# A change to a kernel

A Trainium2 kernel in Tile. Each change is traced through the code before it is run; then its result is given, and at the end why.

## The inputs

From the reference program:

~~~python
D_MODEL = 1024
BATCH = 1
SEQ = 1024
DEPTH = 1
DEC_BATCH = 1
DEC_SEQ = 32
PAST_LEN = 512
CHUNK = 64
N_META = 16
Q_BLOCK = 128
SB_HEADS = 8
SB_HEAD_DIM = 64
SB_WIDTH = SB_HEADS * SB_HEAD_DIM
HG_HEADS = 4
HG_HEAD_DIM = 128
HG_WIDTH = HG_HEADS * HG_HEAD_DIM
D_FF = 2816
EPS = 1e-6
IN_SPLITS = [SB_WIDTH, SB_WIDTH, SB_WIDTH, HG_WIDTH, HG_WIDTH, HG_WIDTH, HG_WIDTH, D_MODEL, D_MODEL]
N_IN = sum(IN_SPLITS)
kernel_name = 'streaming_stickbreak_hgrn2_macaron'
_drawn_inputs = setup_inputs
def setup_inputs(seed: int = 0) -> dict:
    key = jax.random.key(seed)
    ks = jax.random.split(key, 32)
    nrm = lambda k, s, sc: jax.random.normal(k, s, jnp.float32) * sc
    gain = lambda k, s: 1.0 + 0.02 * jax.random.normal(k, s, jnp.float32)
    L_cache = N_META + PAST_LEN
    return {
        'x_prompt': nrm(ks[0], (BATCH, SEQ, D_MODEL), 1.0),
        'x_sample': nrm(ks[1], (DEC_BATCH, DEC_SEQ, D_MODEL), 1.0),
        'cache_sb_k': nrm(ks[2], (DEPTH, DEC_BATCH, L_cache, SB_HEADS, SB_HEAD_DIM), 1.0),
        'cache_sb_v': nrm(ks[3], (DEPTH, DEC_BATCH, L_cache, SB_HEADS, SB_HEAD_DIM), 1.0),
        'state_hgrn': nrm(ks[4], (DEPTH, DEC_BATCH, HG_HEADS, HG_HEAD_DIM, HG_HEAD_DIM), 0.5),
        'meta_tokens': nrm(ks[5], (N_META, D_MODEL), 1.0),
        'ffn1_norm': gain(ks[6], (DEPTH, D_MODEL)),
        'ffn1_w_gate': nrm(ks[7], (DEPTH, D_MODEL, D_FF), D_MODEL ** -0.5),
        'ffn1_w_up': nrm(ks[8], (DEPTH, D_MODEL, D_FF), D_MODEL ** -0.5),
        'ffn1_w_down': nrm(ks[9], (DEPTH, D_FF, D_MODEL), D_FF ** -0.5),
        'mix_norm': gain(ks[10], (DEPTH, D_MODEL)),
        'w_in': nrm(ks[11], (DEPTH, D_MODEL, N_IN), D_MODEL ** -0.5),
        'b_gate': nrm(ks[12], (DEPTH, 2 * D_MODEL), 0.02),
        'hg_lb_logits': nrm(ks[13], (DEPTH + 1, HG_WIDTH), 0.1),
        'hg_out_norm': gain(ks[14], (DEPTH, HG_WIDTH)),
        'w_branch_a': nrm(ks[15], (DEPTH, SB_WIDTH, D_MODEL), SB_WIDTH ** -0.5),
        'w_branch_b': nrm(ks[16], (DEPTH, HG_WIDTH, D_MODEL), HG_WIDTH ** -0.5),
        'w_out': nrm(ks[17], (DEPTH, D_MODEL, D_MODEL), D_MODEL ** -0.5),
        'ffn2_norm': gain(ks[18], (DEPTH, D_MODEL)),
        'ffn2_w_gate': nrm(ks[19], (DEPTH, D_MODEL, D_FF), D_MODEL ** -0.5),
        'ffn2_w_up': nrm(ks[20], (DEPTH, D_MODEL, D_FF), D_MODEL ** -0.5),
        'ffn2_w_down': nrm(ks[21], (DEPTH, D_FF, D_MODEL), D_FF ** -0.5),
        'final_norm': gain(ks[22], (D_MODEL,)),
    }
def setup_inputs(seed=0):
    import zlib
    import numpy as np
    out = dict(_drawn_inputs(seed))
    spreads = {}
    factors = {'ffn1_norm': 5.47,
     'b_gate': 22.554,
     'hg_out_norm': 64.0,
     'ffn2_norm': 8.0,
     'final_norm': 7.965,
     'cache_sb_k': 8.0,
     'cache_sb_v': 6.738}
    for name, (base, spread) in spreads.items():
        noise = np.random.default_rng([zlib.crc32(name.encode()), seed]).standard_normal(out[name].shape)
        drawn = base * np.exp(spread * noise) if base else spread * noise
        out[name] = __import__('jax').numpy.asarray(drawn.astype(out[name].dtype))
    for name, factor in factors.items():
        out[name] = (out[name] * factor).astype(out[name].dtype)
    return out
~~~

## The kernel

This version passes the check below. Parts that the changes do not touch are left out, as marked.

~~~python
from contextlib import ExitStack
import numpy as np
import concourse.bass as bass
import concourse.tile as tile
from concourse import mybir
from concourse._compat import with_exitstack
F32 = mybir.dt.float32
F32R = mybir.dt.float32r
BF16 = mybir.dt.bfloat16
AF = mybir.ActivationFunctionType
ALU = mybir.AluOpType
AX = mybir.AxisListType
P = 128
D = 1024
KC = D // P
N_META = 16
SEQ = 1024
NS = 32
T = N_META + SEQ + NS
SAMP0 = N_META + SEQ
TT = ((0, 400), (400, 384), (784, 288))
TD = ((16, 384), (400, 384), (784, 288))
TW = 400
# ... lines 24 to 30 stand in the diff
HD = 64
HG = 4
L_CACHE = 528
EPS = 1e-6
NEG = -1.0e30
COL_QA, COL_KA, COL_VA, COL_ZF, COL_IH, COL_QH, COL_G, COL_GA, COL_GB = (
    0, 512, 1024, 1536, 2048, 2560, 3072, 3584, 4608)
BL = 32
GW = 384
LEVELS = (64, 32, 16, 8, 4, 2, 1)
NF = len(LEVELS) - 1
def _constants():
    ident = np.eye(P, dtype=np.float32)
# ... lines 44 to 49 left out
    for L in LEVELS[2:]:
        same = (s[:, None] // (2 * L)) == (s[None, :] // (2 * L))
        left = (s[:, None] // L) % 2 == 0
        right = (s[None, :] // L) % 2 == 1
        masks.append((same & left & right).astype(np.float32))
    masks.append(np.eye(BL, dtype=np.float32))
# ... lines 56 to 58 left out
C_ID, C_ON, C_CA, C_SM, C_HG, C_END = 0, 128, 256, 384, 416, 416 + NF * BL
BANKS = {"mm": 2, "z": 4, "tr": 1, "o": 1}
def rev(ap):
    last = ap.ap[-1]
# ... lines 63 to 65 left out
def tile_encoder_step(ctx, tc, x_prompt, x_sample, cache_k, cache_v, state_hgrn, meta_tokens,
# ... lines 67 to 71 left out
    V, A, G = nc.vector, nc.scalar, nc.gpsimd
    class InOrder:
        on, last = False, None
        def queue(self, made):
            if self.on:
                if self.last is not None:
                    tc.add_manual_dep(made.ins, self.last.name, order, reason="order")
                self.last = made.ins
            return made
        def matmul(self, *args, **more):
            return self.queue(nc.tensor.matmul(*args, **more))
        def transpose(self, *args, **more):
            return self.queue(nc.tensor.transpose(*args, **more))
    PE = InOrder()
    table = {"set": None, "used": []}
    order = mybir.DependencyInfo(mybir.DependencyClass.NoSync, mybir.DependencyReason.DATA)
    def functions(name):
        load = A.preload_act_table_set(name).ins
        for i in table["used"]:
            tc.add_manual_dep(load, i.name, order, reason="table")
        table["set"], table["used"], table["name"] = load, [], name
    def act(out, in_, func, **more):
        i = A.activation(out, in_, func, **more).ins
        tc.add_manual_dep(i, table["set"].name, order, reason="table")
# ... lines 96 to 109 stand in the diff
    ident = cst[:, C_ID:C_ID + P]
    causal = cst2[:, :P]
    smask = cst2[:, C_SM - C_CA:C_SM - C_CA + NS]
    hmask = cst2[:, C_HG - C_CA:C_HG - C_CA + NF * BL]
    ones = cst[:, C_ON:C_ON + P]
    gains = base.tile([P, 3, KC], F32, name="gains")
    nc.gpsimd.dma_start(gains[:, 0, :], ffn1_norm[0].rearrange("(k p) -> p k", p=P))
    identb = base.tile([P, P], BF16, name="identb")
    causalb = base.tile([P, P], BF16, name="causalb")
    epsb = base.tile([P, 1], F32, name="epsb")
    V.memset(epsb, EPS)
    oneb = base.tile([P, 1], F32, name="oneb")
    V.memset(oneb, 1.0)
    functions("natural_log_exp_and_others")
    class Wide:
        def __init__(self, tag, dt):
            self.tiles = [base.tile([P, KC, max(n, SLOTS[j] * QW // 2)], dt, tag=f"{tag}{j}", name=f"{tag}{j}")
                          for j, (_, n) in enumerate(TT)]
        def __getitem__(self, key):
            p, k, s = key
            for tile_, (t0, n) in zip(self.tiles, TT):
# ... lines 131 to 133 left out
    big = Wide
    def weights(parts, own=None):
        raw = wp.tile([P, D], F32, tag="raw", name="raw", bufs=2)
        n = 0
        for src, k in parts:
            m = src.shape[-1]
            dst = raw[:, n:n + k * m]
            if k > 1:
                nc.sync.dma_start(dst.rearrange("p (k m) -> p k m", k=k),
                                  src.rearrange("(k p) m -> p k m", p=P))
            else:
                nc.sync.dma_start(dst, src)
            n += k * m
        if own is None:
            hi = wp.tile([P, D], F32R, tag="whi", name="whi")
            lo = wp.tile([P, D], F32R, tag="wlo", name="wlo")
        else:
            hi, lo = own()
        A.activation(hi, raw, AF.Copy)
        V.tensor_tensor(lo, raw, hi.bitcast(F32), op=ALU.subtract)
        return hi, lo
    mark = [None]
    def products(ps, n, terms):
        last = len(terms) - 1
        for j, (wh, wl, xh, xl) in enumerate(terms):
            PE.matmul(ps[:, :n], wh, xh, start=(j == 0), stop=False)
            PE.matmul(ps[:, :n], wh, xl, start=False, stop=False)
            mark[0] = PE.matmul(ps[:, :n], wl, xh, start=False, stop=(j == last)).ins
    def ktile(w, k):
        return w[:, k * P:(k + 1) * P]
    def split(dst_h, dst_l, src):
        A.activation(dst_h, src, AF.Copy)
        V.tensor_tensor(dst_l, src, dst_h.bitcast(F32), op=ALU.subtract)
    width = [TW]
    homes = {"junk": ("ms", 1), "diag": ("ys", 1)}
    def temp(pool, tag, bufs=2):
        tag, bufs = homes.get(tag, (tag, bufs))
        return pool.tile([P, width[0]], F32, tag=tag, name=f"t_{tag}", bufs=bufs)
    def normalise(pool, srcs, xh, xl, j, R, t0, n):
        s = slice(t0, t0 + n)
        for k in range(KC):
            g = gains[:, j, k:k + 1]
            A.activation(xh[:, k, s], srcs[k], AF.Copy, scale=g)
            V.scalar_tensor_tensor(xl[:, k, s], srcs[k], g, xh[:, k, s].bitcast(F32),
                                   op0=ALU.mult, op1=ALU.subtract)
        tots = []
        for first, last, eng in ((0, 5, G), (5, KC, V)):
            tot = temp(pool, "tot")
            A.activation(tot[:, :n], srcs[first], AF.Square)
            for k in range(first + 1, last):
                sq = temp(pool, "sq")
                A.activation(sq[:, :n], srcs[k], AF.Square)
                eng.tensor_tensor(tot[:, :n], tot[:, :n], sq[:, :n], op=ALU.add)
            tots.append(tot)
        def finish():
            ps = bank(rotate=True)
            PE.matmul(ps[:, :n], ones, tots[0][:, :n], start=True, stop=False)
            PE.matmul(ps[:, :n], ones, tots[1][:, :n], start=False, stop=True)
            scale_rows(pool, ps, R, t0, n)
        waiting.append(finish)
    waiting = []
    def finish_one():
        while waiting:
            waiting.pop(0)()
    def scale_rows(pool, ps, R, t0, n, eng=G):
        s = slice(t0, t0 + n)
        ms = pool.tile([P, width[0]], F32, tag="ms", name="ms", bufs=1)[:, :n]
        y = pool.tile([P, width[0]], F32, tag="ys", name="ys", bufs=1)[:, :n]
        A.activation(ms, ps[:, :n], AF.Identity, scale=1.0 / D, bias=epsb)
        act(y, ms, AF.Ln)
        act(y, y, AF.Exp, scale=-0.5)
        eng.tensor_tensor(ms, ms, y, op=ALU.mult)
        eng.tensor_tensor(ms, ms, y, op=ALU.mult)
        eng.tensor_scalar(ms, ms, -0.5, 1.5, op0=ALU.mult, op1=ALU.add)
        eng.tensor_tensor(R[:, s], y, ms, op=ALU.mult)
    def chunks(acc, t0, n):
        return [acc[:, k, t0:t0 + n] for k in range(KC)]
    def silu(out, in_):
        if table["name"] != "silu_and_others":
            functions("silu_and_others")
        act(out, in_, AF.Silu)
    x1_dram = dram.tile([P, KC, T], F32, name="x1_dram")
# ... lines 216 to 222 stand in the diff
    def constants():
        nc.sync.dma_start(cst2, const[:, C_CA:])
        for j, g in ((1, mix_norm), (2, ffn2_norm)):
            nc.sync.dma_start(gains[:, j, :], g[0].rearrange("(k p) -> p k", p=P))
        nc.sync.dma_start(bg, b_gate[0].rearrange("(k p) -> p k", p=P))
        nc.sync.dma_start(hgn, hg_out_norm[0].rearrange("(k p) -> p k", p=P))
        for l in range(2):
            nc.sync.dma_start(lg[:, l, :], hg_lb_logits[l].rearrange("(k p) -> p k", p=P))
    def slots(tag, j, dt, n=None, qw=QW):
        n = SLOTS[j] if n is None else n
        return base.tile([P, n, 4, qw], dt, tag=f"{tag}{j}", name=f"{tag}{j}s")
    def product(ps, w, x, first):
        wh, wl = w
        xh, xl = x
        n = xh.shape[-1]
        for k in range(4):
            for j, (a, b) in enumerate(((wh, xh), (wh, xl), (wl, xh))):
# ... lines 240 to 256 stand in the diff
            qw, where = self.qw, self.where
            gw = self.ahead.pop(c) if c in self.ahead else self.block(self.w_gate, c)
            uw = self.block(self.w_up, c)
            g = self.tile("g", [P, T])
            for q in range(4):
                before(q)
                b, th = divmod(q, 2)
                pss = []
                for wh, wl in (gw, uw):
                    ps = bank(rotate=True)
                    for kh in range(2):
                        ks = slice(kh * 512, (kh + 1) * 512)
                        product(ps, (wh[:, ks], wl[:, ks]), self.B[kh, th, b], kh == 0)
                    pss.append(ps)
# ... lines 271 to 277 stand in the diff
            h = wp.tile([P, D], F32R, tag="whi", name="whi")
            l = wp.tile([P, D], F32R, tag="wlo", name="wlo")
            split(h[:, :n], l[:, :n], raw)
            return [(h[:, x:x + 512], l[:, x:x + 512]) for x in range(0, n, 512)]
        def unit(self, w, i, gs, gate):
            qw, where, hilo, X = self.qw, self.where, self.hilo, self.X
            raws = []
            for x in range(2):
                raw = self.tile("raw2", [P, D]) if x else wp.tile([P, D], F32, tag="raw", name="raw", bufs=2)
                c = 2 * i + x
                nc.sync.dma_start(raw.rearrange("p (k m) -> p k m", k=KC),
                                  w[0][:, c * P:(c + 1) * P].rearrange("(k p) m -> p k m", p=P))
                raws.append(raw)
            a11, a12, a21, a22 = (r[:, x:x + 512] for r in raws for x in (0, 512))
            A11, A12 = hilo(raws[0], D)
            sa = self.tile("S", [P, D])
            s2, s1 = sa[:, :512], sa[:, 512:]
            V.tensor_tensor(s1, a21, a22, op=ALU.add)
            V.tensor_tensor(s2, s1, a11, op=ALU.subtract)
            S2, S1 = hilo(sa, D)
            sb = self.tile("S", [P, D])
            V.tensor_tensor(sb[:, :512], a11, a21, op=ALU.subtract)
            V.tensor_tensor(sb[:, 512:], a12, s2, op=ALU.subtract)
            S3, S4 = hilo(sb, D)
            A22, = hilo(a22, 512)
            def out(c, th, b, part, ps):
                to = where(gs[c], th, b)
                if gate:
                    if part is not None:
                        V.tensor_tensor(to, part, ps[:, :qw], op=ALU.add)
                    silu(to, ps[:, :qw] if part is None else to)
                else:
# ... lines 310 to 387 stand in the diff
        def extra(j, dt):
            return pool.tile([P, 4, QW], dt, tag=f"xe{j}", name=f"xe{j}", bufs=1)
        sources = ((meta_tokens, 0, N_META), (x_prompt[0], N_META, SEQ), (x_sample[0], SAMP0, NS))
        def load(dst, p0, t0, n):
            for src, c, r in sources:
                a, b = max(t0, c), min(t0 + n, c + r)
                if a < b:
                    nc.sync.dma_start(dst[p0 + a - t0:p0 + b - t0], src[a - c:b - c])
        ODD = QW - 2 * P
        odds = pool.tile([P, D], F32, tag="xe3", name="odds", bufs=1)
        G.memset(odds, 0.0)
        rows = []
        for q in range(4):
            for h in range(2):
                tag, n = (("g", 4), ("g", 4), ("raw2", 2), ("S", 2))[q]
                xt = pool.tile([P, D], F32, tag=tag, name="xt", bufs=n)
                load(xt, 0, q * QW + h * P, P)
                rows.append(xt)
            if q == 0:
                for x in range(4):
                    load(odds, 32 * x, x * QW + 2 * P, ODD)
        half = base.tile([P, 4], F32, name="half")
        V.memset(half, -0.5)
        R = base.tile([P, T], F32, tag="R", name="R")
        functions("silu_and_others")
        def scales(tiles):
# ... lines 414 to 416 left out
            for j, xt in enumerate(tiles):
                for h in range(2):
                    junk = temp(pool, "junk")
                    A.activation(junk.bitcast(BF16)[:, :512], xt[:, h * 512:(h + 1) * 512], AF.Square,
                                 accum_out=ss[:, h, j:j + 1])
            ms, y, r1 = ss[:, 0, :m], ss[:, 1, :m], ss[:, 2, :m]
# ... lines 423 to 446 left out
        last = [extra(j, F32) for j in range(2)]
        def value(kh, th, b):
            return last[b] if (kh, th) == (1, 0) else plain[b][:, {(0, 0): 0, (0, 1): 1, (1, 1): 2}[kh, th]]
        def columns(q):
            b, th = divmod(q, 2)
# ... lines 452 to 466 left out
        def sums(b):
# ... lines 468 to 481 left out
            if b == 0:
                X["T2", b] = extra(2, F32R), extra(3, F32R)
                X["T3", b] = free[:, 0], free[:, 1]
                X["spare"] = free[:, 2]
            else:
                X["T2", b] = free[:, 0], free[:, 1]
                X["T3", b] = free[:, 2], extra(1, F32R)
            split(*X["T2", b], t2)
            split(*X["T3", b], t3)
            return t4
        def columns_ahead(q):
            if q == 0:
                r = scales(rows[0:2] + [odds])
                found.append(r[2])
                spread(0, r[:2], found[0])
                columns(0)
            if q < 3:
                spread(q + 1, scales(rows[2 * q + 2:2 * q + 4]), found[0])
                columns(q + 1)
        found = []
        ff.plain(0, columns_ahead)
        t4s = [sums(b) for b in range(2)]
        ff.plain(1)
        constants()
        for b in range(2):
            X["T4", b] = B[0, 1, b]
# ... lines 508 to 525 stand in the diff
        def project(col, evac, tiles=TT):
            project_all([(col, evac)], tiles)
        def project_all(units, tiles=TT, rotate=False, between=None):
            ws = [weights([(w_in[0][:, col:col + P], KC)]) for col, _ in units]
            pending = []
            for t0, n in tiles:
                for (wh, wl), (_, evac) in zip(ws, units):
                    ps = bank("mm", rotate=rotate)
                    products(ps, n, [(ktile(wh, k), ktile(wl, k), xh[:, k, t0:t0 + n], xl[:, k, t0:t0 + n])
                                     for k in range(KC)])
                    if pending:
                        pending.pop()()
                    later = evac(ps, t0, n)
                    if later:
                        pending.append(later)
                    if between:
                        between()
            if pending:
                pending.pop()()
        raw_gates = []
        def zf_unit(h):
            def evac(ps, t0, n):
# ... lines 548 to 550 left out
                if not waiting:
# ... lines 552 to 557 left out
        PE.on = True
        project_all([zf_unit(h) for h in range(3)], TT, True, lambda: waiting and waiting.pop(0)())
        PE.on, PE.last = False, None
# ... lines 561 to 564 left out
    def gate_spec(pool, j):
        def evac(ps, t0, n):
            st = pool.tile([P, GW], F32, tag="gst", name="gst", bufs=2)
# ... lines 568 to 570 left out
    units = list(range(16))
    fill = (1, 0, 1, 1, 0, 1, 1, 0, 1, 1, 1, 0)
    with tc.tile_pool(name="hg", bufs=1) as pool:
        def g_unit(h):
            def evac(ps, t0, n):
                st = pool.tile([P, GW], F32, tag="gst", name="gst", bufs=2)
# ... lines 577 to 766 left out
                    return pool.tile([P, P], F32, tag="S", name="S", bufs=4)
# ... lines 768 to 817 left out
    with tc.tile_pool(name="at", bufs=1) as pool:
# ... lines 819 to 836 left out
            left = pool.tile([P, 513], F32, tag="left", name="left", bufs=4)
# ... lines 838 to 851 left out
        def flip(at, rows, cols, tag="tr"):
# ... lines 853 to 866 left out
            def __init__(self, p, i, k0, k1, carry, group):
                self.p, self.i, self.k0, self.k1, self.carry, self.group = p, i, k0, k1, carry, group
                self.n = k1 - k0
                self.diag = k1 == P * (i + 1)
                self.cols = [(c, P) for c in range(0, self.n, P)]
# ... lines 872 to 909 left out
            def __init__(self, p, k0, k1, carry, group):
                self.p, self.k0, self.k1, self.carry, self.group = p, k0, k1, carry, group
                self.n = k1 - k0
                self.cols = [(c, min(P, self.n)) for c in range(0, self.n, P)]
# ... lines 914 to 943 left out
            def __init__(self, p, both):
                self.p, self.both = p, both
            def scores(self):
                p = self.p
                kc = pool.tile([P, 5, P], F32, tag="raw", name="kc", bufs=3)
# ... lines 949 to 998 left out
            def __init__(self, p, both):
                self.p, self.both = p, both
# ... lines 1001 to 1023 left out
            f = pool.tile([P, T], F32, tag="raw", name="raw", bufs=3)
# ... lines 1025 to 1107 left out
        first = stream(pair_units(0))
        for _ in range(9):
# ... lines 1110 to 1113 left out
        PE.on = True
# ... lines 1115 to 1140 left out
        PE.on = False
    oh, ol = big("xh", F32R), big("xl", F32R)
    for t0, n in TD:
        for k in range(KC):
            split(oh[:, k, t0:t0 + n], ol[:, k, t0:t0 + n], oab[:, k, t0:t0 + n])
    width[0] = GW
    with tc.tile_pool(name="f2", bufs=2) as pool:
        acc = big("acc", F32)
        for t0, n in TD:
            nc.sync.dma_start(acc[:, :, t0:t0 + n], x1_dram[:, :, t0:t0 + n])
        def merge(m):
            wh, wl = weights([(w_branch_a[0][:, m * P:(m + 1) * P], 4), (w_branch_b[0][:, m * P:(m + 1) * P], 4)])
            mh = pool.tile([P, T], F32R, tag="mh", name="mh", bufs=4)
            ml = pool.tile([P, T], F32R, tag="ml", name="ml", bufs=4)
            ga = pool.tile([P, T], F32, tag="ga", name="ga")
            gb = pool.tile([P, T], F32, tag="gb", name="gb")
            for j, g in ((m, ga), (8 + m, gb)):
                nc.sync.dma_start(g[:, N_META:], gate_dram[j, :, N_META:])
                act(g[:, N_META:], g[:, N_META:], AF.Sigmoid, bias=bg[:, j:j + 1])
            for t0, n in TD:
                s = slice(t0, t0 + n)
                for k0, g in ((0, ga), (4, gb)):
                    ps = bank(rotate=True)
                    products(ps, n, [(ktile(wh, k), ktile(wl, k), oh[:, k, s], ol[:, k, s])
                                     for k in range(k0, k0 + 4)])
                    V.tensor_tensor(g[:, s], ps[:, :n], g[:, s], op=ALU.mult)
                G.tensor_tensor(ga[:, s], ga[:, s], gb[:, s], op=ALU.add)
# ... lines 1168 to 1177 stand in the diff
                tot = temp(pool, "tot")
                A.activation(tot[:, :n], acc[:, first, t0:t0 + n], AF.Square)
                for k in range(first + 1, last):
                    sq = temp(pool, "sq")
                    A.activation(sq[:, :n], acc[:, k, t0:t0 + n], AF.Square)
                    eng.tensor_tensor(tot[:, :n], tot[:, :n], sq[:, :n], op=ALU.add)
                tots.append(tot)
            def finish():
                ps = bank(rotate=True)
# ... lines 1187 to 1190 left out
            waiting.append(finish)
        def kept():
            hi, lo = ([slots(tag, j, F32R, None, QW2) for j in range(3)] for tag in ("xh", "xl"))
            B.update({key: (hi[x // 3][:, x % 3], lo[x // 3][:, x % 3]) for x, key in enumerate(PLACES)})
        def pieces(q):
            a, e = N_META + q * QW2, N_META + (q + 1) * QW2
            return [(max(a, t0) - a, max(a, t0), min(e, t0 + n) - max(a, t0)) for t0, n in TD
                    if max(a, t0) < min(e, t0 + n)]
        def operands(t0, n):
            for q in range(4):
                for c, t, w in pieces(q):
                    if not t0 <= t < t0 + n:
                        continue
                    b, th = divmod(q, 2)
# ... lines 1205 to 1211 left out
        def sums(b):
            def f32s(tag):
                return ff.tile(tag, [P, 4, QW2])
            def less(out, kh, th, other, oh=None):
                cuts = sorted({x for q in (2 * b, 2 * b + 1) for c, _, w in pieces(q) for x in (c, c + w)})
                def at(kh, th, c, w):
                    t = N_META + (2 * b + th) * QW2 + c
                    return acc[:, 4 * kh:4 * kh + 4, t:t + w]
# ... lines 1220 to 1223 left out
                return pool.tile([P, 4, QW2], F32R, tag="mh", name="xe", bufs=4)
# ... lines 1225 to 1253 left out
        def out_block(cs, mids, last):
            ws = [weights([(w_out[0][c * P:(c + 1) * P, :], 1)], ff.spare if x == 2 else None) for x, c in enumerate(cs)]
# ... lines 1256 to 1261 left out
            if last:
                ff.ahead[0] = ff.block(ffn2_w_gate, 0)
                for t0, n in TD:
                    for m in range(KC):
# ... lines 1266 to 1268 left out
                        if m == 2:
                            finish_one()
                    squares(t0, n)
            else:
                for m in range(KC):
                    for t0, n in TD:
                        one(m, t0, n)
        mids = {}
        for m in range(KC):
            mids[m] = merge(m)
            if m in (2, 4):
                out_block((m - 2, m - 1), [mids.pop(m - 2), mids.pop(m - 1)], False)
            if m == 6:
                out_block((4,), [mids.pop(4)], False)
        functions("natural_log_exp_and_others")
        kept()
        PE.on = True
        out_block((5, 6, 7), [mids.pop(m) for m in range(5, KC)], True)
        ff.plain(0, after=lambda q: finish_one())
        PE.on, PE.last = False, None
        t4s = [sums(b) for b in range(2)]
        ff.plain(1)
        for b in range(2):
            X["T4", b] = B[0, 1, b]
# ... lines 1293 to 1319 stand in the diff
                V.tensor_tensor(rs[:r], ss[:r, 0:1], ss[:r, 1:2], op=ALU.add)
                act(rs[:r], rs[:r], AF.Sqrt, scale=1.0 / D, bias=epsb[:r])
                V.reciprocal(rs[:r], rs[:r])
                for hf in range(2):
                    cs = slice(hf * 512, (hf + 1) * 512)
                    V.scalar_tensor_tensor(yt[:r, cs], pss[hf][:r], rs[:r], gfin[:r, cs],
                                           op0=ALU.mult, op1=ALU.mult)
                if j < 8:
# ... lines 1328 to 1336 stand in the diff
        "ffn2_norm", "ffn2_w_gate", "ffn2_w_up", "ffn2_w_down", "final_norm"]
_OUTS = [(1, SEQ, D), (1, NS, D), (1, 1, N_META + SEQ, SB_HEADS, HD), (1, 1, N_META + SEQ, SB_HEADS, HD),
         (1, 1, HG, P, P), (1, 1, NS, SB_HEADS, HD), (1, 1, NS, SB_HEADS, HD), (1, 1, HG, P, P)]
def kernel(**inputs):
    import concourse.bacc as _bacc
    from concourse.bass_utils import run_bass_kernel_spmd as _run
    nc = _bacc.Bacc("TRN2", target_bir_lowering=False, num_devices=1)
    arrays, args = {}, []
    for name in _INS + ["const"]:
        a = _constants() if name == "const" else np.ascontiguousarray(inputs[name])
        arrays[f"in_{name}_dram"] = a
        args.append(nc.dram_tensor(f"in_{name}_dram", a.shape, mybir.dt.from_np(a.dtype), kind="ExternalInput").ap())
    for i, shape in enumerate(_OUTS):
        args.append(nc.dram_tensor(f"out_{i}_dram", shape, F32, kind="ExternalOutput").ap())
# ... lines 1351 to 1353 left out
    return tuple(r.results[0][f"out_{i}_dram"] for i in range(len(_OUTS)))
~~~

## The check

Each version is built for the chip and then run in the instruction-level simulator with its race detector on. The run must end, and the outputs must be finite and agree with the reference within bounds. A version can fail by a data race, a semaphore race, a deadlock, NaN or inf, wrong values, a read of memory that it has not written, or a refusal by the build. The simulator fills memory that was never written with NaN and refuses most reads of bytes that still belong to an earlier tile. Tile gives a tile its slot at its first write; tiles of one tag take their slots in the order in which the code first writes them, while other ready work may be reordered; a deadlock over slots is found when the kernel is built.

## Change 1, to the kernel above

~~~diff
--- before.py
+++ after.py
@@ -24,7 +24,8 @@
 QW = T // 4
 QW2 = (T - N_META) // 4
 SLOTS = (3, 3, 2)
-PLACES = ((0, 0, 0), (0, 0, 1), (1, 0, 0), (1, 0, 1), (1, 1, 0), (1, 1, 1), (0, 1, 0), (0, 1, 1))
+PLACES = ((0, 0, 0), (1, 0, 0), (1, 1, 0), (0, 1, 0), (0, 0, 1), (1, 0, 1), (1, 1, 1), (0, 1, 1))
+NAMES = ("B11", "T3", "B21", "T2", "T4", "T1", "B22")
 D_FF = 2816
 FC = D_FF // P
 SB_HEADS = 8
@@ -96,14 +97,23 @@
         table["used"].append(i)
     base = ctx.enter_context(tc.tile_pool(name="base", bufs=1))
     wp = ctx.enter_context(tc.tile_pool(name="wp", bufs=3))
-    psum = ctx.enter_context(tc.tile_pool(name="psum", bufs=2, space=bass.MemoryType.PSUM))
+    banks = {}
+    def psum(kind):
+        if "pool" in banks:
+            banks.pop("pool").__exit__(None, None, None)
+        if kind is not None:
+            banks["pool"] = tc.tile_pool(name=kind, bufs=1, space=bass.MemoryType.PSUM)
+            banks["of"] = banks["pool"].__enter__()
     dram = ctx.enter_context(tc.tile_pool(name="dram", bufs=1, space=bass.MemoryType.DRAM))
+    psum("singles")
     rot = [0]
     def bank(tag=None, rotate=False):
         if rotate:
             tag = ("mm", "z", "mm", "z", "tr", "z", "o", "z")[rot[0] % 8]
             rot[0] += 1
-        return psum.tile([P, 512], F32, tag=tag, name=f"ps_{tag}", bufs=BANKS[tag])
+        return banks["of"].tile([P, 512], F32, tag=tag, name=f"ps_{tag}", bufs=BANKS[tag])
+    def two_banks(tag):
+        return banks["of"].tile([P, 2, 512], F32, tag=tag, name=tag, bufs=2 if tag == "pu" else 1)
     cst = base.tile([P, C_CA], F32, name="cst")
     nc.sync.dma_start(cst, const[:, :C_CA])
     cst2 = base.tile([P, C_END - C_CA], F32, name="cst2")
@@ -216,7 +226,7 @@
     gate_dram = dram.tile([16, P, T], F32, name="gate_dram")
     x0_dram = dram.tile([P, KC, T], F32, name="x0_dram")
     x2_dram = dram.tile([P, KC, T], F32, name="x2_dram")
-    mid_dram = dram.tile([FC, P, T], F32, name="mid_dram")
+    mid_dram = [dram.tile([FC // 2, P, 7, 4, qw], F32, name=f"mid{j}_dram") for j, qw in enumerate((QW, QW2))]
     bg = base.tile([P, 16], F32, name="bg")
     hgn = base.tile([P, HG], F32, name="hgn")
     lg = base.tile([P, 2, HG], F32, name="lg")
@@ -240,17 +250,44 @@
                 mark[0] = PE.matmul(ps[:, :n], ktile(a, k), b[:, k, :], start=(first and k == 0 and j == 0),
                                     stop=(k == 3 and j == 2), skip_group_check=True).ins
     class Seven:
-        def __init__(self, pool, t0, qw, w_gate, w_up, tags):
+        def __init__(self, pool, t0, qw, w_gate, w_up, mids, tags, homes):
             self.pool, self.t0, self.qw, self.w_gate, self.w_up, self.tags = pool, t0, qw, w_gate, w_up, tags
+            self.mids, self.homes = mids, homes
             self.B, self.X, self.ahead = {}, {}, {}
+            self.gs, self.later, self.groups = [], [], 0
         def tile(self, name, shape, dt=F32):
             tag, bufs = self.tags[name]
             return self.pool.tile(shape, dt, tag=tag, name=name, bufs=bufs)
         def where(self, g, th, b):
             c = self.t0 + (2 * b + th) * self.qw
             return g[:, c:c + self.qw]
-        def store(self, c, g):
-            nc.sync.dma_start(mid_dram[c, :, self.t0:], g[:, self.t0:])
+        def send(self, i, gs):
+            def part(c, th):
+                return gs[c][:, self.t0:].rearrange("p (b t n) -> p b t n", b=2, t=2)[:, :, th]
+            def away(name, v, left=None, right=None):
+                def work():
+                    if left is not None:
+                        V.tensor_tensor(v, left, right, op=ALU.subtract)
+                    x = NAMES.index(name)
+                    if x % 2:
+                        st = base.tile([P, 2, 2, self.qw], F32R, tag="R", name="st")
+                    else:
+                        st = self.pool.tile([P, 2, 2, self.qw], F32R, tag="st", name="st", bufs=1)
+                    split(st[:, 0], st[:, 1], v)
+                    nc.gpsimd.dma_start(self.mids[i, :, x], st.rearrange("p a b n -> p (a b) n").bitcast(F32))
+                self.later.append(work)
+            b11, b12, b21, b22 = (part(c, th) for c in range(2) for th in range(2))
+            away("B11", b11)
+            away("T1", b11, b12, b11)
+            away("B21", b21)
+            away("T3", b12, b22, b12)
+            away("B22", b22)
+            away("T2", b22, b22, b11)
+            away("T4", b21, b21, b22)
+        def tick(self):
+            self.groups += 1
+            if self.later and self.groups % 2:
+                self.later.pop(0)()
         def block(self, w, c):
             return weights([(w[0][:, c * P:(c + 1) * P], KC)])
         def plain(self, c, before=lambda q: None, after=lambda q: None):
@@ -271,7 +308,9 @@
                 after(q)
                 silu(where(g, th, b), pss[0][:, :qw])
                 V.tensor_tensor(where(g, th, b), pss[1][:, :qw], where(g, th, b), op=ALU.mult)
-            self.store(c, g)
+            self.gs.append(g)
+            if len(self.gs) == 2:
+                self.send(0, self.gs)
         def spare(self):
             return [self.tile("raw2", [P, D], F32R) for _ in range(2)]
         def hilo(self, raw, n):
@@ -310,78 +349,199 @@
                     if part is not None:
                         V.tensor_tensor(part, part, ps[:, :qw], op=ALU.add)
                     V.tensor_tensor(to, ps[:, :qw] if part is None else part, to, op=ALU.mult)
-            two = range(2)
-            parts = [self.tile("s", [P, 4, qw]) for b in two]
+            parts = [self.tile("s", [P, 4, qw]) for b in range(2)]
             x, y, z = {}, {}, {}
-            for b in two:
+            def first(b):
                 x[b] = bank(rotate=True)
                 product(x[b], A11, X["B11", b], True)
                 A.activation(parts[b][:, 0], x[b][:, :qw], AF.Copy)
-            for b in two:
+            def second(b):
                 z[b] = bank(rotate=True)
                 product(z[b], A12, X["B21", b], True)
                 out(0, 0, b, parts[b][:, 0], z[b])
-            for b in two:
+            def third(b):
                 product(x[b], S2, X["T2", b], False)
                 A.activation(parts[b][:, 1], x[b][:, :qw], AF.Copy)
-            for b in two:
+            def fourth(b):
                 y[b] = bank(rotate=True)
                 product(y[b], S1, X["T1", b], True)
                 A.activation(parts[b][:, 2], y[b][:, :qw], AF.Copy)
-            for b in two:
+            def fifth(b):
                 product(x[b], S3, X["T3", b], False)
                 out(1, 1, b, parts[b][:, 2], x[b])
-            for b in two:
+            def sixth(b):
                 product(y[b], S4, X["B22", b], False)
                 out(0, 1, b, parts[b][:, 1], y[b])
-            for b in two:
+            def seventh(b):
                 product(x[b], A22, X["T4", b], False)
                 out(1, 0, b, None, x[b])
+            steps = first, second, third, fourth, fifth, sixth, seventh
+            if i == FC // 2 - 1 and not gate:
+                for b in range(2):
+                    for step in steps:
+                        step(b)
+            else:
+                for step in steps:
+                    for b in range(2):
+                        step(b)
+                    self.tick()
         def rest(self):
             for i in range(1, FC // 2):
                 gs = [self.tile("g", [P, T]) for _ in range(2)]
                 self.unit(self.w_gate, i, gs, True)
                 self.unit(self.w_up, i, gs, False)
-                for x in range(2):
-                    self.store(2 * i + x, gs[x])
-        def down(self, w, tiles, acc, homes, final, after, between):
-            def mid(c):
-                raw = self.tile("g", [P, T])
-                nc.sync.dma_start(raw[:, self.t0:], mid_dram[c, :, self.t0:])
-                mh, ml = (self.pool.tile([P, T], F32R, tag=tag, name=f"mid_{tag}", bufs=n) for tag, n in homes[c % 4])
-                split(mh[:, self.t0:], ml[:, self.t0:], raw[:, self.t0:])
-                return mh, ml
-            pairs = {}
-            def prepare(i):
-                cs = (2 * i, 2 * i + 1)
-                ws = [weights([(w[0][c * P:(c + 1) * P, :], 1)], self.spare if c == FC - 1 else None) for c in cs]
-                pairs[i] = list(zip(ws, [mid(c) for c in cs]))
-            def multiply(i, t0, n):
-                s = slice(t0, t0 + n)
-                for m in range(KC):
-                    ps = bank(rotate=True)
-                    products(ps, n, [(ktile(wh, m), ktile(wl, m), mh[:, s], ml[:, s])
-                                     for (wh, wl), (mh, ml) in pairs[i]])
-                    V.scalar_tensor_tensor(acc[:, m, s], ps[:, :n], 0.5, acc[:, m, s], op0=ALU.mult, op1=ALU.add)
-            last = FC // 2 - 1
-            for i in range(last - 1):
-                prepare(i)
-                for t in tiles:
-                    multiply(i, *t)
-            prepare(last - 1)
-            prepare(last)
+                while self.later:
+                    self.later.pop(0)()
+                self.send(i, gs)
+        def home(self, i):
+            j = i % 3
+            tiles = [slots(tag, j, F32R, None, self.qw) for tag in ("xh", "xl")]
+            for tag, n in self.homes[j]:
+                tiles.append(self.pool.tile([P, 1, 4, self.qw], F32R, tag=tag, name=f"u_{tag}", bufs=n))
+            places = []
+            for t in tiles:
+                x, n = len(places), t.shape[1]
+                nc.sync.dma_start(t.bitcast(F32), self.mids[i, :, x:x + n])
+                places += [t[:, y] for y in range(n)]
+            return dict(zip(NAMES, places))
+        def lanes(self, w, which, own=None):
+            raw = wp.tile([P, D], F32, tag="raw", name="raw", bufs=2)
+            r = raw.rearrange("p (l k h m) -> p l k h m", l=2, k=2, h=2)
+            (k, m), (k1, m1) = which
+            if m == m1:
+                nc.sync.dma_start(raw.rearrange("p (x m) -> p x m", x=4),
+                                  w[0][2 * k * P:(2 * k + 4) * P, m * 256:(m + 1) * 256]
+                                  .rearrange("(x p) m -> p x m", p=P))
+            else:
+                for l, (k, m) in enumerate(which):
+                    nc.sync.dma_start(raw[:, l * 512:(l + 1) * 512].rearrange("p (x m) -> p x m", x=2),
+                                      w[0][2 * k * P:(2 * k + 2) * P, m * 256:(m + 1) * 256]
+                                      .rearrange("(x p) m -> p x m", p=P))
+            a11, a12, a21, a22 = (r[:, :, k, h] for h in range(2) for k in range(2))
+            ah, al = own if own else [self.tile("g", [P, 3, 2, P], F32R) for _ in range(2)]
+            split(ah[:, 0], al[:, 0], a11)
+            split(ah[:, 1], al[:, 1], a12)
+            split(ah[:, 2], al[:, 2], a22)
+            s = self.tile("S", [P, 4, 2, P])
+            V.tensor_tensor(s[:, 2], a21, a22, op=ALU.add)
+            V.tensor_tensor(s[:, 1], s[:, 2], a11, op=ALU.subtract)
+            V.tensor_tensor(s[:, 0], a11, a21, op=ALU.subtract)
+            V.tensor_tensor(s[:, 3], a12, s[:, 1], op=ALU.subtract)
+            sh = wp.tile([P, 4, 2, P], F32R, tag="whi", name="whi")
+            sl = wp.tile([P, 4, 2, P], F32R, tag="wlo", name="wlo")
+            split(sh, sl, s)
+            out = {name: (ah[:, x], al[:, x]) for x, name in enumerate(("A11", "A12", "A22"))}
+            out.update({name: (sh[:, x], sl[:, x]) for x, name in enumerate(("S3", "S2", "S1", "S4"))})
+            return out
+        def down(self, w, resid, final, after, between):
+            qw, last = self.qw, FC // 2 - 1
+            accs = [slots("acc", j, F32, None, qw) for j in range(3)]
+            self.acc = acc = [accs[m // 3][:, m % 3] for m in range(KC)]
+            begun = set()
+            class Job:
+                def __init__(job, W, units, mp, b=None):
+                    job.W, job.units, job.mp, job.b = W, units, mp, b
+                def tile(job, tag):
+                    return two_banks(tag) if job.b is None else bank(rotate=True)
+                def at(job, ps):
+                    return ps[:, :, :qw] if job.b is None else ps[:, :qw]
+                def product(job, ps, a, x, first):
+                    for b in range(2) if job.b is None else (job.b,):
+                        to = ps[:, b, :qw] if job.b is None else ps[:, :qw]
+                        for u, (unit, lane) in enumerate(job.units):
+                            (wh, wl), v = job.W[a], unit[x]
+                            for j, (p, q) in enumerate(((wh, b), (wh, 2 + b), (wl, b))):
+                                mark[0] = PE.matmul(to, p[:, lane], v[:, q], start=(first and u == 0 and j == 0),
+                                                    stop=(u == len(job.units) - 1 and j == 2),
+                                                    skip_group_check=True).ins
+                def out(job, mh, th, ps):
+                    m = 2 * job.mp + mh
+                    if job.b is None:
+                        to = acc[m].rearrange("p (b t) n -> p b t n", b=2)[:, :, th]
+                    else:
+                        to = acc[m][:, 2 * job.b + th]
+                    if (m, th) in begun:
+                        V.scalar_tensor_tensor(to, job.at(ps), 0.5, to, op0=ALU.mult, op1=ALU.add)
+                    else:
+                        begun.add((m, th))
+                        A.activation(to, job.at(ps), AF.Copy, scale=0.5)
+                def p1(job):
+                    job.v = job.tile("pv")
+                    job.product(job.v, "A11", "B11", True)
+                    job.u = job.tile("pu")
+                    A.activation(job.at(job.u), job.at(job.v), AF.Copy)
+                def p2(job):
+                    job.f = job.tile("pf")
+                    job.product(job.f, "S3", "T3", True)
+                    job.out(1, 1, job.f)
+                def p3(job):
+                    job.product(job.v, "A12", "B21", False)
+                    job.out(0, 0, job.v)
+                def p4(job):
+                    job.product(job.u, "S2", "T2", False)
+                    job.out(1, 0, job.u)
+                def p5(job):
+                    job.product(job.f, "A22", "T4", False)
+                    job.out(1, 0, job.f)
+                def p6(job):
+                    job.product(job.u, "S1", "T1", False)
+                    job.out(1, 1, job.u)
+                def p7(job):
+                    job.product(job.u, "S4", "B22", False)
+                    job.out(0, 1, job.u)
+            def run(jobs):
+                before = None
+                for job in jobs:
+                    job.p1()
+                    if before:
+                        before.p6()
+                    job.p2()
+                    job.p3()
+                    if before:
+                        before.p7()
+                    job.p4()
+                    job.p5()
+                    before = job
+                before.p6()
+                before.p7()
+            units = {}
+            def add_residual(m):
+                r = self.tile("s", [P, 4, qw])
+                nc.sync.dma_start(r.rearrange("p q n -> p (q n)"), resid[:, m, self.t0:])
+                V.tensor_tensor(acc[m], acc[m], r, op=ALU.add)
+            def steps():
+                units[0] = self.home(0)
+                W = self.lanes(w, ((0, 2), (0, 3)))
+                units[1] = self.home(1)
+                for l in range(2):
+                    yield Job(W, [(units[0], l)], 2 + l)
+                for s in range(1, last):
+                    for mp in ((0, 1) if s % 2 else (2, 3)):
+                        if mp % 2 == 0:
+                            units[s + 1] = self.home(s + 1)
+                        W = self.lanes(w, ((s - 1, mp), (s, mp)))
+                        if mp % 2 and s > 1:
+                            add_residual((s - 2) // 2 + (4 if s % 2 else 0))
+                        yield Job(W, [(units[s - 1], 0), (units[s], 1)], mp)
+            psum("pairs")
+            PE.on = True
+            run(steps())
+            psum("singles")
+            Ws = [self.lanes(w, ((last - 1, mp), (last, mp))) for mp in (2, 3)]
+            Ws.append(self.lanes(w, ((last, 0), (last, 1)),
+                                 [self.tile("raw2", [P, 3, 2, P], F32R) for _ in range(2)]))
             functions(final)
-            PE.on = True
-            for i, x in ((last - 1, 0), (last - 1, 1), (last, 0), (last - 1, 2), (last, 1), (last, 2)):
-                multiply(i, *tiles[x])
-                if i == last:
-                    after(*tiles[x])
-                elif x == 2:
-                    between()
+            for b in range(2):
+                jobs = [Job(Ws[x], [(units[last - 1], 0), (units[last], 1)], 2 + x, b) for x in range(2)]
+                jobs += [Job(Ws[2], [(units[last], l)], l, b) for l in range(2)]
+                run(jobs)
+                after(b)
+                between()
             PE.on, PE.last = False, None
     with tc.tile_pool(name="f1", bufs=2) as pool:
-        ff = Seven(pool, 0, QW, ffn1_w_gate, ffn1_w_up,
-                   dict(g=("g", 4), s=("s", 2), S=("S", 2), raw2=("raw2", 2)))
+        ff = Seven(pool, 0, QW, ffn1_w_gate, ffn1_w_up, mid_dram[0],
+                   dict(g=("g", 4), s=("s", 2), S=("S", 2), raw2=("raw2", 2)),
+                   ((("xe2", 1),), (("xe3", 1),), (("xe0", 1), ("xe1", 1), ("st", 1))))
         B, X = ff.B, ff.X
         def f32s(tag, bufs=2):
             return pool.tile([P, 4, QW], F32, tag=tag, name=tag, bufs=bufs)
@@ -508,18 +668,18 @@
             split(*X["T4", b], t4s[b])
             X["B11", b], X["B21", b], X["B22", b] = B[0, 0, b], B[1, 0, b], B[1, 1, b]
         ff.rest()
-        acc = big("acc", F32)
-        for t0, n in TT:
-            nc.sync.dma_start(acc[:, :, t0:t0 + n], x0_dram[:, :, t0:t0 + n])
-        xh1, xl1 = big("xh", F32R), big("xl", F32R)
-        R1 = base.tile([P, T], F32, tag="R", name="R")
-        homes.update(tot=("tot", 2), sq=("g", 4))
-        def after1(t0, n):
-            nc.sync.dma_start(x1_dram[:, :, t0:t0 + n], acc[:, :, t0:t0 + n])
-            normalise(pool, chunks(acc, t0, n), xh1, xl1, 1, R1, t0, n)
-        ff.down(ffn1_w_down, TT, acc, ((("xe2", 1), ("xe3", 1)), (("S", 2), ("S", 2)),
-                                       (("xe0", 1), ("xe1", 1)), (("s", 2), ("s", 2))),
-                "natural_log_exp_and_others", after1, finish_one)
+        fed = {}
+        homes.update(tot=("s", 2), sq=("S", 2))
+        def after1(b):
+            if not fed:
+                fed.update(xh=big("xh", F32R), xl=big("xl", F32R), R=base.tile([P, T], F32, tag="R", name="R"))
+            flat = [a.rearrange("p q n -> p (q n)") for a in ff.acc]
+            for t0, n in TT[1:] if b else TT[:1]:
+                for m in range(KC):
+                    nc.sync.dma_start(x1_dram[:, m, t0:t0 + n], flat[m][:, t0:t0 + n])
+                normalise(pool, [a[:, t0:t0 + n] for a in flat], fed["xh"], fed["xl"], 1, fed["R"], t0, n)
+        ff.down(ffn1_w_down, x0_dram, "natural_log_exp_and_others", after1, lambda: None)
+        xh1, xl1, R1 = fed["xh"], fed["xl"], fed["R"]
         homes.clear()
         oab = big("acc", F32)
         xh, xl, R = xh1, xl1, R1
@@ -1168,10 +1328,11 @@
                 split(mh[:, s], ml[:, s], ga[:, s])
             return mh, ml
         R2 = base.tile([P, T], F32, tag="R", name="R")
-        ff = Seven(pool, N_META, QW2, ffn2_w_gate, ffn2_w_up,
-                   dict(g=("ml", 4), s=("ga", 2), S=("gb", 2), raw2=("raw2", 2)))
+        ff = Seven(pool, N_META, QW2, ffn2_w_gate, ffn2_w_up, mid_dram[1],
+                   dict(g=("ml", 4), s=("ga", 2), S=("gb", 2), raw2=("raw2", 2)),
+                   ((("mh", 4),), (("mh", 4),), (("mh", 4), ("mh", 4), ("st", 1))))
         B, X = ff.B, ff.X
-        homes.update(tot=("ga", 2), sq=("gb", 2))
+        homes.update(tot=("ga", 2), sq=("gb", 2), junk=("ms", 1))
         def squares(t0, n):
             tots = []
             for first, last, eng in ((0, 4, G), (4, KC, V)):
@@ -1293,27 +1454,28 @@
             split(*X["T4", b], t4s[b])
             X["B11", b], X["B21", b], X["B22", b] = B[0, 0, b], B[1, 0, b], B[1, 1, b]
         ff.rest()
-        acc = big("acc", F32)
-        for t0, n in TD:
-            nc.sync.dma_start(acc[:, :, t0:t0 + n], x2_dram[:, :, t0:t0 + n])
-        gfin = base.tile([P, D], F32, tag="R", name="gfin")
-        nc.sync.dma_start(gfin, final_norm[None, :].to_broadcast([P, D]))
-        ready = [0]
-        def after2(t0, n):
+        ready, found = [0], []
+        def after2(half):
+            if not found:
+                gfin = base.tile([P, D], F32, tag="R", name="gfin")
+                nc.sync.dma_start(gfin, final_norm[None, :].to_broadcast([P, D]))
+                found.append(gfin)
+            gfin = found[0]
+            acc = [a.rearrange("p q n -> p (q n)") for a in ff.acc]
             while ready[0] < 9:
                 j = ready[0]
                 c0, r = (N_META + j * P, P) if j < 8 else (SAMP0, NS)
-                if c0 + r > t0 + n:
+                if c0 + r > N_META + (half + 1) * 2 * QW2:
                     break
                 ready[0] += 1
-                yt = pool.tile([P, D], F32, tag="ml", name="yt", bufs=4)
+                yt = pool.tile([P, D], F32, tag="mh", name="yt", bufs=4)
                 ss = pool.tile([P, 2], F32, tag="ss", name="ss")
                 junk = temp(pool, "junk").bitcast(BF16)[:, :512]
                 pss = []
                 for hf in range(2):
                     ps = bank(rotate=True)
                     for k in range(4):
-                        PE.transpose(ps[:r, k * P:(k + 1) * P], acc[:, 4 * hf + k, c0:c0 + r], ident)
+                        PE.transpose(ps[:r, k * P:(k + 1) * P], acc[4 * hf + k][:, c0 - N_META:c0 - N_META + r], ident)
                     A.activation(junk[:r], ps[:r], AF.Square, accum_out=ss[:r, hf:hf + 1])
                     pss.append(ps)
                 rs = pool.tile([P, 1], F32, tag="rs", name="rs")
@@ -1328,9 +1490,8 @@
                     nc.sync.dma_start(y_prompt[0, j * P:(j + 1) * P, :], yt)
                 else:
                     nc.sync.dma_start(y_sample[0], yt[:NS])
-        ff.down(ffn2_w_down, TD, acc, ((("mh", 4), ("mh", 4)), (("gb", 2), ("gb", 2)),
-                                       (("mh", 4), ("mh", 4)), (("ga", 2), ("ga", 2))),
-                "sqrt_and_others", after2, lambda: None)
+        ff.down(ffn2_w_down, x2_dram, "sqrt_and_others", after2, lambda: None)
+    psum(None)
 _INS = ["x_prompt", "x_sample", "cache_sb_k", "cache_sb_v", "state_hgrn", "meta_tokens",
         "ffn1_norm", "ffn1_w_gate", "ffn1_w_up", "ffn1_w_down", "mix_norm", "w_in", "b_gate",
         "hg_lb_logits", "hg_out_norm", "w_branch_a", "w_branch_b", "w_out",
~~~

### Trace

1. The hunks, in the diff's order.
   - Constants: `PLACES` is reordered and `NAMES` is added (seven names for operands in DRAM).
   - PSUM: the single pool becomes a swapped pool, "singles" or "pairs", through `psum(kind)`. `two_banks` adds tags pv, pf and pu.
   - `mid_dram` becomes two DRAM tiles `[11, P, 7, 4, qw]`, for QW=268 and QW2=264.
   - `Seven`: `store` gives way to `send`, `away`, the queue `later` and `tick`. Staging tiles use tags "R" (base) and "st".
   - `plain` appends to `gs` and sends pair 0 after its second call.
   - `unit`: the seven steps become functions, with a tick after each except in the last up unit.
   - `rest`, `home`, `lanes` and `down` are new: operands are read back from `mids`, and products run in Winograd form in PSUM.
   - f1, f2: `after1` and `after2` take a half. Tags for tot, sq and yt change, and `psum(None)` closes the pool.

2. PSUM size. "pairs" holds pv 1, pf 1 and pu 2 tiles, each `[P, 2, 512]` F32, which is two banks: 2+2+4 = 8. "singles" holds 2+4+1+1 = 8. Both fill the eight banks, and the earlier pool exits before the next enters. Each half `b` writes 268 columns in its own 2 KiB bank, so the one-bank rule for a matmul output holds.

3. Is the algebra in `send` and `down` right? Here b11, b12 are chunk 0 at th 0, 1, and b21, b22 are chunk 1. T1 = b12-b11 overwrites b11 after "B11" left. T3 = b22-b12 overwrites b12. T2 = b22-T1 overwrites b22 after "B22" left. T4 = b21-T2 overwrites b21 after "B21" left.
   - `lanes` gives S1 = a21+a22 (index 2), S2 = S1-a11 (1), S3 = a11-a21 (0) and S4 = a12-S2 (3), matching ("S3","S2","S1","S4").
   - c11 = A11·B11 + A12·B21. c21 = (P1 + S2T2) + (S3T3 + A22T4); T4's reversed sign turns the usual minus into plus. c22 = S3T3 + P1 + S2T2 + S1T1. c12 = P1 + S2T2 + S1T1 + S4·B22. All four agree.

4. Coverage of units by `steps`, with last = 10.
   - mp 2,3: unit 0 alone, then s=2 (1,2), 4 (3,4), 6 (5,6), 8 (7,8), and finally (9,10).
   - mp 0,1: s=1 (0,1) through s=9 (8,9), then unit 10 through `Ws[2]`.
   - `home(s + 1)` loads unit 2 at s=1 and unit 10 at s=9.
   - Residuals: s=2 to 9 give m = 0,4,1,5,2,6,3,7. At s=2, mp=3, job mp 1 has already run p6 and p7 of mp 0, so acc[0] is begun. Each m occurs once.

5. Slots in "pairs". Is pv refilled while read? Its last reader is p3's output, written before the next p1. The last reader of pf is p5, before the next p2. pu has two buffers, and job n+1 runs p6 and p7 of job n before job n+2 takes a slot. No wait cycle over slots follows from these lines.

6. Staging size. `st` is `[P, 2, 2, 268]` F32R, 4288 bytes; the tag "R" tile is T·4 = 1072·4 = 4288. It fits. Within one `away`, `split` writes both halves of `st` before the DMA reads it.

7. Who writes `self.mids[i]` before `home(i)` reads it? The only writer is `nc.gpsimd.dma_start(self.mids[i, :, x], ...)` inside `work`. `work` is not run by `send`; it is queued by `self.later.append(work)`. The queue is popped in two places only: `tick` (odd `groups`) and `while self.later: self.later.pop(0)()` in `rest`.
   - First trip, i=1: `later` holds the 7 entries of pair 0, queued by the second `plain`. The gate unit ticks groups 1 to 7 and pops at 1, 3, 5, 7; the up unit ticks 8 to 14 and pops at 9, 11, 13. All 7 run. The while finds none, then `self.send(1, gs)` queues 7.
   - Middle trip, i=5: groups 57 to 70 pop 7 entries of pair 4, and pair 5 is queued.
   - Last trip, i=10: the gate unit ticks 127 to 133 and pops 4 entries of pair 9. The up unit takes the branch `if i == FC // 2 - 1 and not gate` and does not tick. The while runs the remaining 3 of pair 9. Then `self.send(i, gs)` queues 7 entries for pair 10, and the loop ends.

8. Does anything drain these 7 afterwards? After `ff.rest()`, f1 runs `fed = {}`, `homes.update(...)`, the definition of `after1`, and `ff.down`. In `down`, `run`, `steps`, `home`, `lanes`, `add_residual` and the seven Job methods mention neither `later` nor `tick`. `between` is `lambda: None`, and `after1` does not touch the queue. `unit` is not called again on this object, and f2 builds a new `Seven` with its own empty `later`. The whole of `down` stands in the diff, so no omitted line can sit there.

9. Consequence. At s=9, mp=0, `units[s + 1] = self.home(s + 1)` issues `nc.sync.dma_start(t.bitcast(F32), self.mids[i, :, x:x + n])` with i=10. i%3 = 1 gives tiles of 3, 3 and 1 places, so all seven `NAMES` are read. No instruction has written `mid_dram[0][10]`; the simulator's fill there is NaN. `Ws[0..2]` would use these in both halves. f2 repeats the fault with `mid_dram[1][10]`.

10. A second place: PSUM seeded by ScalarE. p1 copies P1 into `job.u`, then p4 issues matmuls with start False. The Trainium skill's PSUM page says ScalarE writes do not change the written-bits, so bits must remain from earlier matmuls. In "pairs", preceding 268-column products in all eight rotated banks leave them set. In f2, `after2(0)` transposes j=0 to 3 (c0+r ≤ 544), two banks each: eight banks. If each transpose starts its own group, the last leaves only columns 384 to 511 set, and half b=1 would lose P1. The transpose's start flag is not printed, so this is only a possible fault, and later than step 9.

11. Weighing. Step 9 holds on every schedule, since the writing instructions are never emitted. It precedes f2, where step 10 could matter. The forecast is a read of DRAM never written: the operands of pair 10 in the first `down`. NaN reaching the matmuls is the same fault seen one instruction later.

Verdict before the run: it reads memory that it has not written, or goes out of bounds (chance of passing: 4 in 100).

### Result

The version produced NaN or inf.

~~~text
NonfiniteError: mid0_dram_82 has 411648 nan elements, 100%
~~~

## Trying a fix

Steps 7 to 9 found this fault. The message's `mid0_dram_82` is `mid_dram[0]`, and 411648 = 128·3·4·268 is the first three-place read in `home(10)`. The repair must emit the seven queued works of pair 10 before `home(10)` reads them; here `rest` drains `later` after its loop, for both objects.

~~~diff
--- before.py
+++ after.py
@@ -394,4 +394,6 @@
                     self.later.pop(0)()
                 self.send(i, gs)
+            while self.later:
+                self.later.pop(0)()
         def home(self, i):
             j = i % 3
~~~

The drain emits all seven writes of pair 10 before any `home` call, in f1 and f2. Its staging tiles precede the `u_st` home and the later "R" tiles in code order, so it adds no slot cycle and no space. The remaining risk is the fault of step 10: `after2(0)` may clear written-bits under the ScalarE seeds of half 1 in f2, giving wrong values. Chance of passing: 60 in 100.

The patched version read memory that it had not written, or went out of bounds.

~~~text
RuntimeError: Attempt to read data for sbuf tensor R_8262 (id: 665) accessed memory that's potentially conflicting with
  - st_5751 (line 273, id: 475)
~~~

### A second try, on top of the first

The first fault is gone and one it hid shows. `R_8262` is likely `fed["R"]`; line 273 makes the staging tile `st_5751` of tag "R", so some R columns were read before their write. Before the change, `between=finish_one` finished tile 0 in `down`, leaving two entries in `waiting` for `project_all`. Now `between` is `lambda: None`, so three remain. The pop follows each `evac`; the left-out lines of `zf_unit` likely read R columns 0 to 399 at once. One pop after `down` restores two; inside `down` it would chain tile 0's sum before half 1. Step 10's possible loss of P1 is mended too: half jobs compute P1 into `job.u` on the PE instead of seeding it.

~~~diff
--- before.py
+++ after.py
@@ -472,5 +472,8 @@
                     job.product(job.v, "A11", "B11", True)
                     job.u = job.tile("pu")
-                    A.activation(job.at(job.u), job.at(job.v), AF.Copy)
+                    if job.b is None:
+                        A.activation(job.at(job.u), job.at(job.v), AF.Copy)
+                    else:
+                        job.product(job.u, "A11", "B11", True)
                 def p2(job):
                     job.f = job.tile("pf")
@@ -682,4 +685,5 @@
                 normalise(pool, [a[:, t0:t0 + n] for a in flat], fed["xh"], fed["xl"], 1, fed["R"], t0, n)
         ff.down(ffn1_w_down, x0_dram, "natural_log_exp_and_others", after1, lambda: None)
+        waiting.pop(0)()
         xh1, xl1, R1 = fed["xh"], fed["xl"], fed["R"]
         homes.clear()
~~~

Tile 0's columns of R are written before the first `evac`, and the other two entries are popped before tile 1, as before the change. The added P1 product starts its own group, so earlier transposes cannot spoil it; it fills the same `job.u` that the copy filled, so no tile and no space is added. The left-out `zf_unit` lines and slots later in `hg` and f2 remain the risk. Chance of passing: 77 in 100.

The patched version passed the check.

The run confirms the drain and that the two hunks together let the version pass, though not on a chip. It proves neither hunk alone: the reading of `zf_unit` is a guess at left-out lines. "inside `down` it would chain tile 0's sum before half 1" holds only between the halves; a pop after half 1 would not. The patch cures, but gives up P1's copy in all sixteen half jobs, though only f2's half 1 follows transposes.

## Why change 1 failed

The first rule is the checker's: memory never written is NaN. Before the change `store` issued its DMA at once, so no write could be left in a queue. A chip would be harmed too: the code never stores these operands, so pair 10 would multiply whatever DRAM held (not run).

The runs showed a second fault, also set off by this change. Tile orders a read after the writes that the code has already traced. A write emitted later by a closure in `waiting` comes too late for it, and the simulator refuses most reads of bytes that still belong to an earlier tile. `project_all` runs its pop after each `evac`, so it covers only the tiles whose columns of R are needed later. The first tile's columns have to be finished before it starts. Before the change `between`, then `finish_one`, did that inside `down`. That `zf_unit` reads R at once in its `evac` is likely rather than shown, since those lines are left out.

The trace in hindsight. The forecast named the right fault, but the run reported it as NaN or inf, at the load from DRAM itself, and not as a read of memory that was not written. Steps 7 and 8 decided it, and both hold. What the trace missed is the second fault: step 8 noted that `between` is `lambda: None`, but asked only what that meant for `later`, and did not ask who empties `waiting`. Step 10 rested on an unprinted transpose start flag, and no run settles it: the patched version starts P1 afresh in the half jobs, so it passed without that exposure. Step 1 calls `rest` and `down` new, though both stood in `Seven` before the change and were rewritten; nothing turned on this.

To carry over. When a change defers work into a queue, or drops a call that drained one, run the queue by hand from its first entry to its last: check that every entry is popped before the first read of the bytes it writes.
